# A change to a kernel

A Trainium2 kernel in raw Bass. Each change is traced through the code before it is run; then its result is given, and at the end why.

## The inputs

From the reference program:

~~~python
D_MODEL = 1024
BATCH = 1
SEQ = 512
DEPTH = 1
MEM_LEN = 256
H_MEM = 4
MEM_HD = 128
MEM_WIDTH = H_MEM * MEM_HD
Q_BLOCK = 128
H_MLA = 8
MLA_NOPE = 64
MLA_ROPE = 32
MLA_V = 64
Q_LORA = 384
KV_LORA = 256
ROPE_THETA = 10000.0
MLA_WIDTH = H_MLA * MLA_V
H_FOX = 8
FOX_HD = 64
FOX_WIDTH = H_FOX * FOX_HD
MIX_WIDTH = MLA_WIDTH + FOX_WIDTH
IN_SIZES = (Q_LORA, KV_LORA, MLA_ROPE, FOX_WIDTH, FOX_WIDTH, FOX_WIDTH, H_FOX)
IN_COLS = Q_LORA + KV_LORA + MLA_ROPE + 3 * FOX_WIDTH + H_FOX
D_FF = -(-(8 * D_MODEL) // (3 * 256)) * 256
EPS = 1e-6
kernel_name = "hymba_style_mla_fox_hybrid"
_drawn_inputs = setup_inputs
def setup_inputs(seed: int = 0) -> dict:
    key = jax.random.key(seed)
    ks = jax.random.split(key, 24)
    def dense(k, shape, fan_in):
        return jax.random.normal(k, shape, jnp.float32) * (fan_in ** -0.5)
    def gain(k, shape):
        return 1.0 + 0.02 * jax.random.normal(k, shape, jnp.float32)
    return {
        "x": jax.random.normal(ks[0], (BATCH, SEQ, D_MODEL), jnp.float32),
        "mem": jax.random.normal(ks[1], (BATCH, MEM_LEN, D_MODEL), jnp.float32),
        "mix_norm_g": gain(ks[2], (DEPTH, D_MODEL)),
        "w_in": dense(ks[3], (DEPTH, D_MODEL, IN_COLS), D_MODEL),
        "cq_norm_g": gain(ks[4], (DEPTH, Q_LORA)),
        "ckv_norm_g": gain(ks[5], (DEPTH, KV_LORA)),
        "w_uq": dense(ks[6], (DEPTH, Q_LORA, H_MLA * (MLA_NOPE + MLA_ROPE)), Q_LORA),
        "w_ukv": dense(ks[7], (DEPTH, KV_LORA, H_MLA * (MLA_NOPE + MLA_V)), KV_LORA),
        "forget_bias": jax.random.uniform(ks[8], (DEPTH, H_FOX), jnp.float32, 2.0, 6.0),
        "mla_out_g": gain(ks[9], (DEPTH, MLA_WIDTH)),
        "fox_out_g": gain(ks[10], (DEPTH, FOX_WIDTH)),
        "w_out": dense(ks[11], (DEPTH, MIX_WIDTH, D_MODEL), MIX_WIDTH),
        "mem_q_norm_g": gain(ks[12], (DEPTH, D_MODEL)),
        "mem_kv_norm_g": gain(ks[13], (DEPTH, D_MODEL)),
        "w_mq": dense(ks[14], (DEPTH, D_MODEL, MEM_WIDTH), D_MODEL),
        "w_mkv": dense(ks[15], (DEPTH, D_MODEL, 2 * MEM_WIDTH), D_MODEL),
        "w_mo": dense(ks[16], (DEPTH, MEM_WIDTH, D_MODEL), MEM_WIDTH),
        "ffn_norm_g": gain(ks[17], (DEPTH, D_MODEL)),
        "w_gate": dense(ks[18], (DEPTH, D_MODEL, D_FF), D_MODEL),
        "w_up": dense(ks[19], (DEPTH, D_MODEL, D_FF), D_MODEL),
        "w_down": dense(ks[20], (DEPTH, D_FF, D_MODEL), D_FF),
        "final_norm_g": gain(ks[21], (D_MODEL,)),
    }
def setup_inputs(seed=0):
    import zlib
    import numpy as np
    out = dict(_drawn_inputs(seed))
    spreads = {}
    factors = {'cq_norm_g': 5.555,
     'ckv_norm_g': 3.524,
     'mla_out_g': 5.284,
     'fox_out_g': 5.096,
     'mem_q_norm_g': 8.0,
     'mem_kv_norm_g': 8.0,
     'ffn_norm_g': 5.162,
     'final_norm_g': 2.74}
    for name, (base, spread) in spreads.items():
        noise = np.random.default_rng([zlib.crc32(name.encode()), seed]).standard_normal(out[name].shape)
        drawn = base * np.exp(spread * noise) if base else spread * noise
        out[name] = __import__('jax').numpy.asarray(drawn.astype(out[name].dtype))
    for name, factor in factors.items():
        out[name] = (out[name] * factor).astype(out[name].dtype)
    return out
~~~

## The kernel

This version passes the check below. Parts that the changes do not touch are left out, as marked.

~~~python
from contextlib import ExitStack
import numpy as np
import concourse.bass as bass
from concourse import mybir
F32 = mybir.dt.float32
F32R = mybir.dt.float32r
BF16 = mybir.dt.bfloat16
ALU = mybir.AluOpType
ACT = mybir.ActivationFunctionType
AX = mybir.AxisListType
P = 128
D = 1024
SEQ = 512
MEM = 256
NT = SEQ // P
NM = MEM // P
KD = D // P
NH = 8
HD = 64
ROPE = 32
QK = HD + ROPE
Q_LORA = 384
KV_LORA = 256
CQ, CKV = Q_LORA // P, KV_LORA // P
H_MEM = 4
MEM_HD = 128
D_FF = 2816
NF = D_FF // P
HALF = 512
EPS = 1e-6
SLOT = 1024
TILE_ORDER = (3, 2, 0, 1)
RAW = 3
SPLIT = 2
MLA_SCALE = float(QK) ** -0.5
FOX_SCALE = float(HD) ** -0.5
MEM_SCALE = float(MEM_HD) ** -0.5
MASKED = 1e30
P_OFF = [0, 128, 384, 768]
P_COLS = 1280
NC_LAT = CQ + CKV
RF = ROPE + NH
MEMT_SLOT = (0, 6)
MEM_SQUARE_SLOT = 3
SLOTS = 3
def fitted(fam):
    plan = {}
    names, first = [("cT", c) for c in range(NC_LAT - 1)], 0
    if fam == 1:
        names, first = [("mk", h) for h in range(H_MEM)], 8 * SLOTS - 4 * H_MEM
        for m in range(NM):
            for half in range(2):
                plan[MEMT_SLOT[m] + half] = (("memT", m, half), 3)
    room, n = 8 * SLOTS - first, 4 * len(names)
    plan.update({first + q * room // n: (names[q // 4], q % 4) for q in range(n)})
    return plan
C_CQ, C_CKV, C_ROPE, C_QF, C_KF, C_VF, C_F = 0, 384, 640, 672, 1184, 1696, 2208
MEM_STEPS = ([("mq", 0), ("mq", 1), ("MS", 0), ("mq", 2), ("MPT", 0), ("MS", 1), ("mq", 3), ("MPV", 0), ("MPT", 1),
              ("MS", 2), ("MPV", 1), ("mo", 0, 0, 0), ("mo", 0, 0, 1), ("MPT", 2), ("MS", 3), ("MPV", 2),
              ("mo", 0, 0, 2), ("mo", 0, 0, 3), ("MPT", 3), ("MPV", 3)]
             + [("mo", 0, 2, t) for t in range(NT)] + [("mo", 1, k, t) for t in range(NT) for k in (0, 2)])
OUT_BANKS = [(4, 5, 7, 0), (1, 2, 3, 6)] * 2
class Banks:
    def __init__(self):
        self.turns = [0] * 8
        self.hi_turns = [0] * 8
        self.use = {}
    def add(self, key, bank, split=False):
        self.turns[bank] += 1
        if split:
            self.hi_turns[bank] += 1
        self.use[key] = (bank, self.turns[bank], self.hi_turns[bank])
def plan_banks():
    bk = Banks()
    for t in range(NT):
        for half in range(2):
            bk.add(("xT", t, half), 2 * t + half, True)
    for t in range(NT):
        bk.add(("vf", t), t, True)
    bk.add(("rf",), 4)
    for t in range(NT):
        bk.add(("qf", t), 4 + t)
    bk.add(("rft",), 0)
    bk.add(("cum",), 0)
    for t in range(NT):
        bk.add(("kf", t), t)
    s_turn = [0]
    def attention(heads):
        first, last = heads[0], heads[-1]
        plan = fitted(first // NH)
        def scores(g, i):
            bk.add(("S", g, i), s_turn[0] % 2)
            if i == 2:
                bk.use[("S", g, 0)] = bk.use[("S", g, 2)]
            s_turn[0] += 1
        def transposed(g, part):
            bk.add(("PT", g, part), (2, 3, 6)[part], True)
        def qkt(g):
            bk.add(("QT", g), 4, True)
            bk.add(("KT", g), 5, True)
        def fit(g, slot):
            name, quarter = plan.get((g - first) * SLOTS + slot, (None, 0))
            if name and (quarter == 0 or name[0] == "memT"):
                bk.add(name, 7, True)
        qkt(first)
        for g in heads:
            scores(g, 3)
            scores(g, 2)
            fit(g, 0)
            if g < last:
                qkt(g + 1)
            if g > first + 1:
                bk.add(("PV", g - 2), 6, True)
            if g > first:
                transposed(g - 1, 0)
            scores(g, 1)
            fit(g, 1)
            if g > first:
                transposed(g - 1, 1)
                transposed(g - 1, 2)
            fit(g, 2)
        bk.add(("PV", last - 1), 6, True)
        if first == 0:
            bk.add(("cT", NC_LAT - 1), 7, True)
        else:
            for t in range(NT):
                bk.add(("out", 0, t), OUT_BANKS[0][t])
        for part in range(3):
            transposed(last, part)
        bk.add(("PV", last), 6, True)
    attention(list(range(NH)))
    bk.add(("cssq",), 7)
    for t in range(NT):
        for n in range(2):
            bk.add(("uq", t, n), 2 * t + n)
    for t in range(NT):
        for n in range(2):
            bk.add(("ukv", t, n), 2 * t + n, True)
    bk.add(("ssq", 0), 6)
    attention(list(range(NH, 2 * NH)))
    for stage in range(1, 4):
        if stage == 2:
            bk.add(("ssq", 1), 4)
        for t in range(NT):
            bk.add(("out", stage, t), OUT_BANKS[stage][t])
    for m in range(NM):
        bk.add(("mv", m), m, True)
    for t in range(NT):
        for half in range(2):
            bk.add(("h1T", t, half), (2 * t + half + 2) % 8, True)
    for step in MEM_STEPS:
        if step[0] == "mq":
            bk.add(step, 4 + step[1], True)
        elif step[0] == "MS":
            for u in range(2):
                bk.add(("MS", step[1], u), u)
        elif step[0] == "MPT":
            for j in range(NM):
                bk.add(("MPT", step[1], j), 2 + j, True)
        elif step[0] == "MPV":
            bk.add(step, 2, True)
        elif step[0] == "mo" and step[2] == 0:
            bk.add(("mo", step[1], step[3]), 4 * (1 - step[1]) + step[3])
    for t in range(NT):
        for half in range(2):
            bk.add(("h2T", t, half), (2 * t + half) % 8, True)
    for f in range(NF):
        bk.add(("gate", f), 2 * (f % 4))
        bk.add(("up", f), 2 * (f % 4) + 1)
    for t in range(NT):
        for n in range(2):
            bk.add(("down", t, n), 2 * t + n)
    return bk.use
def build(nc, a, out):
    use = plan_banks()
    with ExitStack() as ctx:
        def sb(name, shape, dt=F32):
            return ctx.enter_context(nc.sbuf_tensor(name, shape, dt))
        def sem(name):
            return ctx.enter_context(nc.semaphore(name))
        w_raw = sb("w_raw", [P, RAW, SLOT])
        w_hi = sb("w_hi", [P, SPLIT, SLOT], F32R)
        w_lo = sb("w_lo", [P, SPLIT, SLOT], F32R)
        xt_hi = sb("xt_hi", [P, KD, SEQ], F32R)
        xt_lo = sb("xt_lo", [P, KD, SEQ], F32R)
        resid = sb("resid", [P, NT, D])
        work = sb("work", [P, 2, D])
        nat = sb("nat", [P, 2 * NT * NH * QK])
        arena = sb("arena", [P, NF * 2 * HALF], F32R)
        ident = sb("ident", [P, P])
        ident_bf = sb("ident_bf", [P, P], BF16)
        mask_bf = sb("mask_bf", [P, P], BF16)
        upto = sb("upto", [P, P])
        ones = sb("ones", [P, P])
        rope_tab = sb("rope_tab", [P, 2, NT, ROPE])
        rope_a = sb("rope_a", [P, NT, ROPE])
        rope_b = sb("rope_b", [P, NT, ROPE])
        krf = sb("krf", [P, NT, ROPE + NH])
        kro = sb("kro", [P, NT, ROPE])
        fbias = sb("fbias", [P, NH])
        fz = sb("fz", [P, NT, NH])
        fa = sb("fa", [P, NT, NH])
        fe = sb("fe", [P, NT, NH])
        fl = sb("fl", [P, NT, NH])
        logf = sb("logf", [P, NT, NH])
        g_out = sb("g_out", [P, NH])
        g_lat = sb("g_lat", [P, NC_LAT])
        q_scale = sb("q_scale", [P, NT])
        NNORM = 4 + 4 + 4 + 8 + 2 + 4 + 4 + 4
        ssq = sb("ssq", [P, NNORM])
        msq = sb("msq", [P, NNORM])
        rstd = sb("rstd", [P, NNORM])
        neg_half = sb("neg_half", [P, 4])
        neg_max = sb("neg_max", [P, 2 * NH, NT])
        row_sum = sb("row_sum", [P, 2 * NH, NT])
        row_inv = sb("row_inv", [P, 2 * NH, NT])
        resid_flat = resid[:, :, :].rearrange("p t n -> p (t n)")
        work_flat = work[:, :, :].rearrange("p t n -> p (t n)")
        nat_q = nat[:, 0:NT * NH * QK].rearrange("p (t h c) -> p t h c", t=NT, h=NH)
        nat_k = nat[:, NT * NH * QK:].rearrange("p (t h c) -> p t h c", t=NT, h=NH)
        g_mix = nat[:, 0:D]
        x_rows = [work[:, 0, :], work[:, 1, :], nat[:, D:2 * D], nat[:, 2 * D:3 * D]]
        lat_acc = resid_flat[:, 2560:3584].rearrange("p (f n) -> p f n", f=2)
        lat_tmp = resid_flat[:, 3584:4096]
        mem_row = resid_flat[:, 2560:3584]
        q_cos, q_sin = (resid_flat[:, i * NT * NH * ROPE:(i + 1) * NT * NH * ROPE].rearrange(
            "p (t h c) -> p t h c", t=NT, h=NH) for i in range(2))
        rf_t = resid_flat[0:RF, 0:SEQ]
        sq_acc = work_flat[:, 0:HALF]
        g_memkv = [resid_flat[:, 3584:4096], work_flat[:, HALF:2 * HALF]]
        sq_tmp = work_flat[:, 2 * HALF:4 * HALF].rearrange("p (f n) -> p f n", f=2)
        h_rows = [work[:, 0, :], work[:, 1, :], nat[:, 0:D], nat[:, D:2 * D]]
        g_memq, g_ffn, g_final = (nat[:, 2048 + i * D:3072 + i * D] for i in range(3))
        silu_buf = nat[:, 0:2 * HALF].rearrange("p (s n) -> p s n", s=2)
        h_buf = nat[:, 2 * HALF:4 * HALF].rearrange("p (s n) -> p s n", s=2)
        def region(start, *dims):
            n = int(np.prod(dims))
            ap = arena[:, start:start + n]
            if len(dims) == 2:
                ap = ap.rearrange("p (a b) -> p a b", a=dims[0])
            return ap
        qt_hi, qt_lo, kt_hi, kt_lo = (region(i * 1024, 2, HALF) for i in range(4))
        pt_hi, pt_lo = region(4096, 2, P_COLS), region(6656, 2, P_COLS)
        ct_hi, ct_lo = region(9216, NC_LAT, HALF), region(11776, NC_LAT, HALF)
        vm_hi, vm_lo = xt_hi[:, 0:4, :], xt_lo[:, 0:4, :]
        vf_hi, vf_lo = region(14336, NT, HALF), region(16384, NT, HALF)
        of_hi, of_lo = region(18432, NT, HALF), region(20480, NT, HALF)
        om_hi, om_lo = vf_hi, vf_lo
        mt_hi, mt_lo = (x[:, 4:8, :].rearrange("p a (b n) -> p (a b) n", b=2) for x in (xt_hi, xt_lo))
        mem_junk = [region(start, 1, D)[:, 0, :] for start in (6656, 12288)]
        mk_hi, mk_lo = region(9216, H_MEM, MEM), region(10240, H_MEM, MEM)
        mv_hi, mv_lo = region(11264, NM, HALF), region(12288, NM, HALF)
        mq_hi, mq_lo = region(0, H_MEM, HALF), region(2048, H_MEM, HALF)
        mp_hi, mp_lo = region(18432, 4, HALF), region(20480, 4, HALF)
        mo_hi, mo_lo = region(14336, H_MEM, HALF), region(16384, H_MEM, HALF)
        ht_hi, ht_lo = region(0, NF, HALF), region(NF * HALF, NF, HALF)
        bank = [ctx.enter_context(nc.psum_tensor(f"bank{i}", [P, HALF], F32)) for i in range(8)]
        bank_full = [sem(f"bank_full{i}") for i in range(8)]
        bank_hi = [sem(f"bank_hi{i}") for i in range(8)]
        bank_free = [sem(f"bank_free{i}") for i in range(8)]
        x_loaded = [sem(f"x_loaded{t}") for t in range(NT)]
        x_again = sem("x_again")
        consts_loaded = sem("consts_loaded")
        g_mix_loaded = sem("g_mix_loaded")
        mem_loaded = [sem(f"mem_loaded{m}") for m in range(NM)]
        late_loaded = sem("late_loaded")
        w_loaded = [sem(f"w_loaded{i}") for i in range(RAW)]
        w_hi_done = sem("w_hi_done")
        w_lo_done = sem("w_lo_done")
        w_used = sem("w_used")
        consts_made = sem("consts_made")
        nat_cleared = sem("nat_cleared")
        ssq_ready = sem("ssq_ready")
        rstd_ready = sem("rstd_ready")
        xn_ready = sem("xn_ready")
        forget_z = sem("forget_z")
        forget_l = sem("forget_l")
        logf_ready = sem("logf_ready")
        krope_nat = sem("krope_nat")
        max_ready = sem("max_ready")
        exp_done = sem("exp_done")
        inv_ready = sem("inv_ready")
        probs_ready = sem("probs_ready")
        sq_ready = sem("sq_ready")
        sq_added = sem("sq_added")
        lat_sq_ready = sem("lat_sq_ready")
        lat_sq_added = sem("lat_sq_added")
        q_scale_ready = sem("q_scale_ready")
        qrope_nat = sem("qrope_nat")
        resid_done = sem("resid_done")
        silu_done = sem("silu_done")
        h_done = sem("h_done")
        h_hi_done = sem("h_hi_done")
        h_lo_done = sem("h_lo_done")
        stored = sem("stored")
        act_chain = sem("act_chain")
        dve_chain = sem("dve_chain")
        pool_chain = sem("pool_chain")
        def rows(w):
            return w.rearrange("(k p) n -> p k n", p=P)
        slabs = []
        def slab(key, *pieces):
            slabs.append((key, pieces))
# ... lines 304 to 337 left out
        NS = len(slabs)
# ... lines 339 to 368 left out
        def slab_cols(n):
            return slabs[n][1][0][0] * slabs[n][1][0][1]
        def split_of(key, k, c0, c1):
            n = number[key]
            width = slabs[n][1][0][1]
            s = slice(k * width + c0, k * width + c1)
            return w_hi[:, n % SPLIT, s], w_lo[:, n % SPLIT, s]
        N_X, N_CQ, N_CKV, N_OUT, N_MEM, N_H1, N_H2, N_H3 = 0, 4, 8, 12, 20, 22, 26, 30
        def ssq_step(col):
            return col + 1 if col < N_CQ else col - 15
        def norm_step(col):
            if col < N_CQ:
                return col + 1
            steps = {N_CQ: 5, N_CKV: 6, N_MEM: 7, N_OUT: 8, N_MEM + 1: 9, N_OUT + 4: 10}
            return steps[col] if col in steps else col - 11
        XN_X, XN_MEM, XN_H1, XN_H2, XN_H3 = 0, 4, 8, 12, 16
        def score_col(i):
            return 3 * P if i == 0 else 0
        def squares_added(g):
            return 3 * (g // NH) + (g % NH) // 2
        block = ctx.enter_context(nc.Block())
        @block.sync
        def _(sp):
            def load_slab(n):
                key, pieces = slabs[n]
                slot = n % RAW
                if n >= RAW:
                    sp.wait_ge(w_lo_done, n - RAW + 1)
                for kk, width, c0, c1, src in pieces:
                    dst = w_raw[:, slot, 0:kk * width].rearrange("p (k n) -> p k n", k=kk)[:, :, c0:c1]
                    if isinstance(src, tuple):
                        dst = dst[:, 4 * src[0]:4 * src[0] + 4, :]
                        src = src[1]
                    sp.dma_start(dst, src).then_inc(w_loaded[slot], 16)
# ... lines 403 to 410 left out
            sp.dma_start(g_out[:, 0:4], a["fox_out_g"][0].rearrange("(c p) -> p c", p=P),
                         allow_slow_non_contiguous=True).then_inc(consts_loaded, 16)
            sp.dma_start(g_out[:, 4:8], a["mla_out_g"][0].rearrange("(c p) -> p c", p=P),
                         allow_slow_non_contiguous=True).then_inc(consts_loaded, 16)
            for g, name, n in ((g_lat[:, 0:CQ], "cq_norm_g", CQ), (g_lat[:, CQ:], "ckv_norm_g", CKV)):
                sp.dma_start(g, a[name][0].rearrange("(c p) -> p c", p=P),
                             allow_slow_non_contiguous=True).then_inc(consts_loaded, 16)
            def load_mem(m):
                sp.dma_start(mem_row, a["mem"][0, m * P:(m + 1) * P, :]).then_inc(mem_loaded[m], 16)
# ... lines 420 to 439 left out
            sp.dma_start(g_final, a["final_norm_g"].partition_broadcast(P)).then_inc(late_loaded, 16)
            b, n_turn, _ = use[("PT", 2 * NH - 1, 2)]
            sp.wait_ge(bank_full[b], n_turn)
            sp.dma_start(resid[:, :, :], a["x"][0].rearrange("(t p) n -> p t n", p=P)).then_inc(x_again, 16)
# ... lines 444 to 465 left out
            def link(ins):
                chain[0] += 1
                ins.then_inc(pool_chain, 1)
                pool.wait_ge(pool_chain, chain[0])
            def make_rstd(col, width, dim):
                if N_CQ <= col < N_MEM:
                    b, n, _ = use[("cssq",) if col < N_OUT else ("ssq", (col - N_OUT) // 4)]
                    pool.wait_ge(bank_free[b], n)
                else:
                    pool.wait_ge(ssq_ready, ssq_step(col))
                c = slice(col, col + width)
                link(pool.tensor_scalar(msq[:, c], ssq[:, c], 1.0 / dim, EPS, ALU.mult, ALU.add))
                pool.tensor_tensor(rstd[:, c], msq[:, c], neg_half[:, 0:width], ALU.pow).then_inc(rstd_ready, 1)
# ... lines 479 to 487 left out
            def normalise(g, i):
                pool.wait_ge(inv_ready, 3 * g + {3: 1, 2: 2, 0: 2, 1: 3}[i])
                s = (g % 2) * P_COLS + P_OFF[i]
                p = resid_flat[:, s:s + P * (i + 1)]
                pool.tensor_scalar(p, p, row_inv[:, g, i:i + 1], None, ALU.mult).then_inc(probs_ready, 1)
            def add_squares(g):
                pair = (g % NH) // 2
                if g % 2 == 0 or pair == 0:
                    return
                pool.wait_ge(sq_ready, g + 1)
                n = squares_added(g)
                if n > 1:
                    pool.wait_ge(sq_added, n - 1)
                pool.tensor_tensor(sq_acc, sq_acc, sq_tmp[:, pair % 2, :], ALU.add).then_inc(sq_added, 1)
            def add_latent_squares(c):
                if c in (0, CQ):
                    return
                pool.wait_ge(lat_sq_ready, c + 1)
                if c > 1:
                    pool.wait_ge(lat_sq_added, 1)
                if c > CQ:
                    pool.wait_ge(lat_sq_added, 2)
                acc = lat_acc[:, 0 if c < CQ else 1, :]
                pool.tensor_tensor(acc, acc, lat_tmp, ALU.add).then_inc(lat_sq_added, 1)
# ... lines 512 to 540 left out
        def _(act):
            chain = [0]
            def full(key):
                b, n, _ = use[key]
                act.wait_ge(bank_full[b], n)
                return b
            def take_hi(key, dst, rows_=slice(0, P), cols=slice(0, HALF), scale=1.0, view=None):
                b = full(key)
                src = bank[b][rows_, cols]
                if view:
                    src = view(src)
                act.activation(dst, src, ACT.Copy, scale=scale).then_inc(bank_hi[b], 1)
            def summed(key):
                b, n, _ = use[key]
                act.wait_ge(bank_free[b], n)
            def split_slab(n):
                if n >= NS:
                    return
                cols = slab_cols(n)
                act.wait_ge(w_loaded[n % RAW], loads_upto[n])
                if n >= SPLIT:
                    act.wait_ge(*released[n - SPLIT])
                act.activation(w_hi[:, n % SPLIT, 0:cols], w_raw[:, n % RAW, 0:cols], ACT.Copy).then_inc(w_hi_done, 1)
            def square_rows(src, junk, col):
                act.activation(junk, src, ACT.Square, accum_out=ssq[:, col:col + 1]).then_inc(ssq_ready, 1)
            def take_transposed_half(name, t, half, hi):
                take_hi((name, t, half), hi[:, 4 * half:4 * half + 4, t * P:(t + 1) * P],
                        view=lambda s: s.rearrange("p (c n) -> p c n", c=4))
            def take_transposed(name, t, hi):
                for half in range(2):
                    take_transposed_half(name, t, half, hi)
            def eat(key):
                if number[key] >= 1:
                    split_slab(number[key] + 1)
# ... lines 575 to 612 left out
            def exp_scores(g, i):
                b, n, _ = use[("S", g, i)]
                act.wait_ge(max_ready, 4 * g + {3: 1, 2: 3, 0: 3, 1: 4}[i])
                s = (g % 2) * P_COLS + P_OFF[i]
                w, c = P * (i + 1), score_col(i)
                ins = act.activation(resid_flat[:, s:s + w], bank[b][:, c:c + w], ACT.Exp, scale=-1.0,
                                     bias=neg_max[:, g, i:i + 1], accum_out=row_sum[:, g, i:i + 1])
                if i != 2:
                    ins.then_inc(bank_free[b], 1)
            def pt_hi_half(g, part):
                lo, hi = ((0, 512), (512, 1024), (1024, 1280))[part]
                take_hi(("PT", g, part), pt_hi[:, g % 2, lo:hi], cols=slice(0, hi - lo))
            def attention(first, last, o_hi):
                def qk_hi(g):
                    take_hi(("QT", g), qt_hi[0:QK, g % 2, :], rows_=slice(0, QK))
                    take_hi(("KT", g), kt_hi[0:QK, g % 2, :], rows_=slice(0, QK))
# ... lines 629 to 642 left out
                def fit(g, slot):
                    n = (g - first) * SLOTS + slot
                    name, quarter = plan.get(n, (None, 0))
                    if name and name[0] == "memT":
                        take_transposed_half(*name, mt_hi)
                    elif name:
                        fit_product(name, quarter)
                    if first and n == MEM_SQUARE_SLOT:
                        act.wait_ge(mem_loaded[1], 16)
                        square_rows(mem_row, mem_junk[1], N_MEM + 1)
# ... lines 653 to 691 left out
                else:
                    for k in (4, 6):
                        eat(("out", 0, k))
                for part in range(3):
                    pt_hi_half(last, part)
                head_out(last)
            def take_ssq(fam):
                b = full(("ssq", fam))
                act.activation(ssq[:, N_OUT + 4 * fam:N_OUT + 4 * fam + 4], bank[b][:, 0:4],
                               ACT.Copy).then_inc(bank_free[b], 1)
# ... lines 702 to 775 left out
            def act_ffn(f):
                b, n, _ = use[("gate", f)]
                act.wait_ge(bank_full[b], n)
                if f >= 2:
                    act.wait_ge(h_done, f - 1)
                act.activation(silu_buf[:, f % 2, :], bank[b][:, :], ACT.Silu).then_inc(silu_done, 1)
                act.wait_ge(h_done, f + 1)
                act.activation(ht_hi[:, f, :], h_buf[:, f % 2, :], ACT.Copy).then_inc(h_hi_done, 1)
# ... lines 784 to 796 left out
        def _(dve):
            chain = [0]
            def link(ins):
                chain[0] += 1
                ins.then_inc(dve_chain, 1)
                dve.wait_ge(dve_chain, chain[0])
            def take_lo(key, dst, hi, rows_=slice(0, P), cols=slice(0, HALF), scale=None, view=None):
                b, n, m = use[key]
                dve.wait_ge(bank_hi[b], m)
                src = bank[b][rows_, cols]
                if view:
                    src = view(src)
                if scale is None:
                    dve.tensor_tensor(dst, src, hi.bitcast(F32), ALU.subtract).then_inc(bank_free[b], 1)
                else:
                    dve.scalar_tensor_tensor(dst, src, scale, hi.bitcast(F32), ALU.mult,
                                             ALU.subtract).then_inc(bank_free[b], 1)
            def split_slab(n):
                if n >= NS:
                    return
                cols = slab_cols(n)
                dve.wait_ge(w_hi_done, n + 1)
                dve.tensor_tensor(w_lo[:, n % SPLIT, 0:cols], w_raw[:, n % RAW, 0:cols],
                                  w_hi[:, n % SPLIT, 0:cols].bitcast(F32), ALU.subtract).then_inc(w_lo_done, 1)
            def eat(key):
                if number[key] >= 1:
                    split_slab(number[key] + 1)
            def norm_rows(dst, src, col, gain):
                dve.wait_ge(rstd_ready, norm_step(col))
                return dve.scalar_tensor_tensor(dst, src, rstd[:, col:col + 1], gain, ALU.mult, ALU.mult)
            def take_transposed_half(name, t, half, hi, lo):
                s = (slice(None), slice(4 * half, 4 * half + 4), slice(t * P, (t + 1) * P))
                take_lo((name, t, half), lo[s], hi[s], view=lambda x: x.rearrange("p (c n) -> p c n", c=4))
            def take_transposed(name, t, hi, lo):
                for half in range(2):
                    take_transposed_half(name, t, half, hi, lo)
# ... lines 833 to 876 left out
            def negated_max(g, i):
                b, n, _ = use[("S", g, i)]
                dve.wait_ge(bank_full[b], n)
                c = score_col(i)
                dve.tensor_reduce(neg_max[:, g, i:i + 1], bank[b][:, c:c + P * (i + 1)], AX.X,
                                  ALU.min).then_inc(max_ready, 1)
            def invert(g, i):
                b, n, _ = use[("S", g, i)]
                dve.wait_ge(bank_free[b], n)
                c = slice(0, 3, 2) if i == 2 else slice(i, i + 1)
                dve.reciprocal(row_inv[:, g, c], row_sum[:, g, c]).then_inc(inv_ready, 1)
            def pt_lo_half(g, part):
                lo, hi = ((0, 512), (512, 1024), (1024, 1280))[part]
                take_lo(("PT", g, part), pt_lo[:, g % 2, lo:hi], pt_hi[:, g % 2, lo:hi], cols=slice(0, hi - lo))
            def attention(first, last, o_hi, o_lo):
                def qk_lo(g):
                    r = slice(0, QK)
                    take_lo(("QT", g), qt_lo[r, g % 2, :], qt_hi[r, g % 2, :], rows_=r)
                    take_lo(("KT", g), kt_lo[r, g % 2, :], kt_hi[r, g % 2, :], rows_=r)
                def head_out(g):
                    r = slice(HD * (g % 2), HD * (g % 2) + HD)
                    c = (g % NH) // 2
                    take_lo(("PV", g), o_lo[r, c, :], o_hi[r, c, :], rows_=r, scale=g_out[r, g // 2:g // 2 + 1])
                plan = fitted(first // NH)
                def fit(g, slot):
                    n = (g - first) * SLOTS + slot
                    name, quarter = plan.get(n, (None, 0))
                    if name and name[0] == "memT":
                        take_transposed_half(*name, mt_hi, mt_lo)
                    elif name:
                        fit_product(name, quarter)
                    if first and n == MEM_SQUARE_SLOT + 1:
                        norm_memory(1)
                def fit_product(name, quarter):
                    if quarter == 3:
                        c = name[1]
                        if name[0] == "mk":
                            take_lo(name, mk_lo[:, c, :], mk_hi[:, c, :], cols=slice(0, MEM))
                        else:
                            take_lo(name, ct_lo[:, c, :], ct_hi[:, c, :], scale=g_lat[:, c:c + 1])
# ... lines 917 to 946 left out
                else:
                    for k in (4, 6):
                        eat(("out", 0, k))
                for part in range(3):
                    pt_lo_half(last, part)
                head_out(last)
            def norm_memory(m):
                for h in range(2):
                    s = slice(h * HALF, (h + 1) * HALF)
                    norm_rows(mem_row[:, s], mem_row[:, s], N_MEM + m, g_memkv[h]).then_inc(xn_ready, 1)
# ... lines 957 to 1050 left out
            def dve_ffn(f):
                b, n, _ = use[("up", f)]
                bg = use[("gate", f)][0]
                dve.wait_ge(bank_full[b], n)
                dve.wait_ge(silu_done, f + 1)
                if f >= 2:
                    dve.wait_ge(h_lo_done, f - 1)
                    dve.wait_ge(h_hi_done, f - 1)
                dve.tensor_tensor(h_buf[:, f % 2, :], bank[b][:, :], silu_buf[:, f % 2, :], ALU.mult).then_inc(h_done, 1)
                dve.wait_ge(h_hi_done, f + 1)
                dve.tensor_tensor(ht_lo[:, f, :], h_buf[:, f % 2, :], ht_hi[:, f, :].bitcast(F32),
                                  ALU.subtract).then_inc(h_lo_done, 1)
# ... lines 1063 to 1086 left out
        def _(pe):
            def claim(key):
                b, n, _ = use[key]
                if n > 1:
                    pe.wait_ge(bank_free[b], n - 1)
                return b
            def ready(key):
                b, n, _ = use[key]
                pe.wait_ge(bank_free[b], n)
            def product(dst, a_hi, a_lo, b_hi, b_lo, first, last):
                pe.matmul(dst, a_hi, b_hi, start=first, stop=False, skip_group_check=True)
                pe.matmul(dst, a_hi, b_lo, start=False, stop=False, skip_group_check=True)
                return pe.matmul(dst, a_lo, b_hi, start=False, stop=last, skip_group_check=True)
            def slab_ready(key):
                pe.wait_ge(w_lo_done, number[key] + 1)
            def transpose_half(name, t, half, src):
                b = claim((name, t, half))
                for c in range(4):
                    mm = pe.transpose(bank[b][:, c * P:(c + 1) * P],
                                      src[:, (4 * half + c) * P:(4 * half + c + 1) * P], ident[:, :])
                mm.then_inc(bank_full[b], 1)
            def transpose_rows(name, t, src):
                for half in range(2):
                    transpose_half(name, t, half, src)
# ... lines 1111 to 1134 left out
            def in_projection(name, tile_ready=None, after_first=None):
                tokens_times_weights([(name, k) for k in range(0, KD, 2)], lambda t, n: (name, t), xt_hi, xt_lo,
                                     HALF, list(range(KD)), tile_ready=tile_ready, after_first=after_first)
            def transposed_ready(name, t):
                ready((name, t, 0))
                ready((name, t, 1))
# ... lines 1141 to 1151 left out
            def rf_transposes():
                ready(("rf",))
                b = claim(("rft",))
                for t in range(NT):
                    mm = pe.transpose(bank[b][:, RF * t:RF * (t + 1)], rf_t[:, t * P:(t + 1) * P], ident[0:RF, 0:RF])
                mm.then_inc(bank_full[b], 1)
# ... lines 1158 to 1160 left out
            for t in range(NT):
                for u in range(t + 1):
                    mm = pe.matmul(bank[b][:, t * NH:(t + 1) * NH], upto[:, :] if u == t else ones[:, :],
                                   logf[:, u, :], start=(u == 0), stop=(u == t), skip_group_check=True)
            mm.then_inc(bank_full[b], 1)
            in_projection("kf")
            def weights_times_tokens(key, chunks, cols, rhs_hi, rhs_lo, where=slice(0, SEQ)):
                b = use[key][0]
                for k in chunks:
                    wh, wl = split_of(key, k, 0, P)
                    mm = product(bank[b][:, cols], wh, wl, rhs_hi[:, k, where], rhs_lo[:, k, where], k == 0,
                                 k == KD - 1)
                return mm
            def attention(first, last, v_hi, v_lo):
                def qk_transposes(g):
                    h = g % NH
                    for name, src in (("QT", nat_q), ("KT", nat_k)):
                        b = claim((name, g))
                        for t in range(NT):
                            mm = pe.transpose(bank[b][0:QK, t * P:(t + 1) * P], src[:, t, h, :], ident[:, :])
                        mm.then_inc(bank_full[b], 1)
                def scores(g, *tiles):
# ... lines 1183 to 1186 left out
                    for i in tiles:
# ... lines 1188 to 1190 left out
                        product(bank[b][:, c:c + w], qt_hi[0:QK, g % 2, q], qt_lo[0:QK, g % 2, q],
                                kt_hi[0:QK, g % 2, k], kt_lo[0:QK, g % 2, k], True, False)
                        mm = pe.matmul(bank[b][:, c + i * P:c + w], ident_bf[:, :], mask_bf[:, :], start=False,
                                       stop=True, skip_group_check=True)
                    mm.then_inc(bank_full[b], 1)
                def probs_transposes(g, part):
                    if part == 0:
                        pe.wait_ge(probs_ready, 4 * (g + 1))
                    b = claim(("PT", g, part))
                    blocks = (((0, 0), (1, 0), (2, 0), (3, 0)), ((1, 1), (2, 1), (3, 1), (3, 3)),
                              ((2, 2), (3, 2)))[part]
                    for n, (i, j) in enumerate(blocks):
                        s = (g % 2) * P_COLS + P_OFF[i] + j * P
                        mm = pe.transpose(bank[b][:, n * P:(n + 1) * P], resid_flat[:, s:s + P], ident[:, :])
                    mm.then_inc(bank_full[b], 1)
                def values(g):
                    b = claim(("PV", g))
                    c = (g % NH) // 2
                    for part in range(3):
                        ready(("PT", g, part))
                    for j, s in enumerate((0, 512, 1024, 896)):
                        w = SEQ - P * j
                        vs = slice(c * P, (c + 1) * P)
                        mm = product(bank[b][:, P * j:SEQ], v_hi[:, j, vs], v_lo[:, j, vs],
                                     pt_hi[:, g % 2, s:s + w], pt_lo[:, g % 2, s:s + w], j == 0, j == NT - 1)
                    mm.then_inc(bank_full[b], 1)
                plan = fitted(first // NH)
                def fit(g, slot):
                    name, quarter = plan.get((g - first) * SLOTS + slot, (None, 0))
                    if not name:
                        return
                    if name[0] == "memT":
                        if name[2] == 0:
                            pe.wait_ge(xn_ready, XN_MEM + 2 * (name[1] + 1))
                        transpose_half(*name, mem_row)
                        return
                    fit_product(name, quarter)
# ... lines 1228 to 1264 left out
                else:
                    out_projection(0)
                for part in range(3):
                    probs_transposes(last, part)
                values(last)
            def out_projection(stage):
                fam = stage // 2
                tokens_times_weights([("out", stage, k) for k in ((4, 6) if stage < 2 else (0, 2))],
                                     lambda t, n: ("out", stage, t), *((of_hi, of_lo), (om_hi, om_lo))[fam],
                                     HALF, [0, 1, 2, 3])
            def sum_over_features(b, col, squares):
                for t in range(NT):
                    mm = pe.matmul(bank[b][:, col + t:col + t + 1], squares[:, t * P:(t + 1) * P], ones[:, 0:1],
                                   start=True, stop=True)
                return mm
            def sum_squares(fam):
                b = claim(("ssq", fam))
                pe.wait_ge(sq_added, 3 * (fam + 1))
                sum_over_features(b, 0, sq_acc).then_inc(bank_full[b], 1)
# ... lines 1284 to 1290 left out
            def latents_ready(t):
                if t == 0:
                    for c in range(NC_LAT):
                        ready(("cT", c))
                if t == NT - 1:
                    b = claim(("cssq",))
                    pe.wait_ge(lat_sq_ready, NC_LAT)
                    pe.wait_ge(lat_sq_added, NC_LAT - 2)
                    sum_over_features(b, 0, lat_acc[:, 0, :])
                    sum_over_features(b, 4, lat_acc[:, 1, :]).then_inc(bank_full[b], 1)
# ... lines 1301 to 1335 left out
            def with_all_tokens(key, name=None):
                if name is None:
                    weights_times_tokens(key, range(KD), slice(0, SEQ), xt_hi, xt_lo
                                         ).then_inc(bank_full[use[key][0]], 1)
                    return
                for half in range(2):
                    transposed_ready(name, 2 * half)
                    transposed_ready(name, 2 * half + 1)
                    s = slice(256 * half, 256 * half + 256)
                    mm = weights_times_tokens(key, range(KD), s, xt_hi, xt_lo, where=s)
                mm.then_inc(bank_full[use[key][0]], 1)
            for step in MEM_STEPS:
# ... lines 1348 to 1352 left out
                elif kind == "MS":
                    ready(("mq", h))
                    ready(("mk", h))
                    for u in range(2):
                        b = claim(("MS", h, u))
                        for i in range(2):
                            q = slice((2 * u + i) * P, (2 * u + i + 1) * P)
                            mm = product(bank[b][:, i * MEM:(i + 1) * MEM], mq_hi[:, h, q], mq_lo[:, h, q],
                                         mk_hi[:, h, :], mk_lo[:, h, :], True, True)
                        mm.then_inc(bank_full[b], 1)
                elif kind == "MPT":
# ... lines 1364 to 1399 left out
            def claim_gate(f):
                if f >= 4:
                    pe.wait_ge(silu_done, f - 3)
                    pe.wait_ge(h_done, f - 3)
# ... lines 1404 to 1421 left out
            def down(k, t):
                ts = slice(t * P, (t + 1) * P)
                for n in range(2):
                    b = use[("down", t, n)][0]
                    mm = product(bank[b][:, :], ht_hi[:, k, ts], ht_lo[:, k, ts],
                                 *split_of(("down", k), 0, n * HALF, (n + 1) * HALF), k == 0, k == NF - 1)
                    if k == NF - 1:
                        mm.then_inc(bank_full[b], 1)
                    elif t == (1 if k == 0 else NT - 1) and n == 1:
                        mm.then_inc(w_used, 1)
# ... lines 1432 to 1450 left out
_INS = ["x", "mem", "mix_norm_g", "w_in", "cq_norm_g", "ckv_norm_g", "w_uq", "w_ukv", "forget_bias", "mla_out_g",
        "fox_out_g", "w_out", "mem_q_norm_g", "mem_kv_norm_g", "w_mq", "w_mkv", "w_mo", "ffn_norm_g", "w_gate",
        "w_up", "w_down", "final_norm_g"]
def rope_tables():
    inv = (1.0 / (np.float32(10000.0) ** (np.arange(0, ROPE, 2, dtype=np.float32) / np.float32(ROPE)))).astype(np.float32)
    ang = np.arange(SEQ, dtype=np.float32)[:, None] * inv[None, :]
    cos, sin = np.cos(ang).astype(np.float32), np.sin(ang).astype(np.float32)
    both = [np.concatenate([m, m], axis=1) for m in (cos, sin)]
    return np.stack(both)
def kernel(**inputs):
# ... lines 1461 to 1466 left out
    for name in _INS + ["rope"]:
        v = _np.ascontiguousarray(inputs[name]) if name != "rope" else rope_tables()
        arrays[f"in_{name}_dram"] = v
        aps[name] = nc.dram_tensor(f"in_{name}_dram", v.shape, _mybir.dt.from_np(v.dtype), kind="ExternalInput").ap()
    out = nc.dram_tensor("out_0_dram", (1, SEQ, D), _mybir.dt.float32, kind="ExternalOutput").ap()
# ... lines 1472 to 1475 left out
~~~

## The check

Each version is built for the chip and then run in the instruction-level simulator with its race detector on. The run must end, and the outputs must be finite and agree with the reference within bounds. A version can fail by a data race, a semaphore race, a deadlock, NaN or inf, wrong values, a read of memory that it has not written, or a refusal by the build. The simulator fills memory that was never written with NaN and refuses most reads of bytes that still belong to an earlier tile.

## Change 1, to the kernel above

~~~diff
--- before.py
+++ after.py
@@ -59,7 +59,7 @@
               ("MS", 2), ("MPV", 1), ("mo", 0, 0, 0), ("mo", 0, 0, 1), ("MPT", 2), ("MS", 3), ("MPV", 2),
               ("mo", 0, 0, 2), ("mo", 0, 0, 3), ("MPT", 3), ("MPV", 3)]
              + [("mo", 0, 2, t) for t in range(NT)] + [("mo", 1, k, t) for t in range(NT) for k in (0, 2)])
-OUT_BANKS = [(4, 5, 7, 0), (1, 2, 3, 6)] * 2
+OUT_BANKS = [(4, 7, 0, 1), (2, 3, 5, 6)] * 2
 class Banks:
     def __init__(self):
         self.turns = [0] * 8
@@ -94,7 +94,7 @@
                 bk.use[("S", g, 0)] = bk.use[("S", g, 2)]
             s_turn[0] += 1
         def transposed(g, part):
-            bk.add(("PT", g, part), (2, 3, 6)[part], True)
+            bk.add(("PT", g, part), (2, 3, 5)[part], True)
         def qkt(g):
             bk.add(("QT", g), 4, True)
             bk.add(("KT", g), 5, True)
~~~

### Trace

1. The hunks, in order.
 - `OUT_BANKS` goes from (4,5,7,0),(1,2,3,6) to (4,7,0,1),(2,3,5,6), repeated twice. It moves the PSUM banks of `("out", stage, t)` and their turn numbers on `bank_full` and `bank_free`.
 - `transposed` puts `("PT", g, 2)` in bank 5 instead of 6. It moves turns and hi turns of banks 5 and 6.
 No shape or SBUF range changes.

2. Bank 5 during attention. The plan gives KT(0). Trip g=0 adds KT(1), and trip g=1 adds KT(2), then PT(0,2). Trip g=2 adds KT(3), then PT(1,2). The last trip of family 0, g=7, adds only PT(6,2), and the tail adds PT(7,2). Every entry has `split=True`, so each turn also has a hi turn. One `take_hi` raises `bank_hi[5]` and one `take_lo` raises `bank_free[5]`. `claim` waits for `bank_free[b] >= n - 1`, so KT(3) overwrites only after DVE has taken PT(0,2).

3. Could that new wait close a circle? KT(g+1) now needs PT(g-2,2) taken. PE issued that PT in trip g-1, before trip g's scores, so its data does not depend on KT(g+1). A circle needs ACT or DVE to place a wait that depends on KT(g+1), or on PE work behind it, ahead of the PT(g-2,2) take. Their attention loops are partly left out. PV(g-2), right after KT(g+1) in the plan, already needs all three PT(g-2) parts through `ready`, which bounds how late those takes may come but does not settle their order against KT(g+1). This remains an open risk, with no printed line showing a reversed order.

4. Bank 6 is now PV alone inside attention. PV(g-1) waits for the free of PV(g-2), from `head_out`'s `take_lo`. `values` itself calls `ready(("PT", g, part))` for three parts, using the banks in `use`. Losing the shared bank therefore does not remove the wait that protects `pt_hi` and `pt_lo`.

5. Partial partitions in bank 5. KT writes rows 0:96, and PT writes all 128 partitions by transpose. Reads of KT use `rows_=slice(0, QK)`, and PT part 2 reads columns 0:256, exactly the two blocks written. No accumulating matmul depends on old bits there; PV in bank 6 starts with j == 0 over 0:512.

6. Stage 0 output is planned before the last PT parts. Its banks 4,7,0,1 are disjoint from PT's 2,3,5 and PV's 6. Bank 5 had to leave this tuple, and it did. Otherwise PT(15,2) would wait for out(0,1), whose residual input waits for PT(15,2).

7. Bank 1 is new in stage 0. `s_turn` for head 15 is 45, 46, 47, giving banks 1, 0, 1. Thus out(0,3) waits for S(15,1), freed by `exp_scores(15, 1)`. The scores belong to head 15's ordinary trip, before the tail's `eat(("out", 0, k))`; the exact ACT line is left out. `invert` waits on that same free turn, and later increments on bank 1 cannot reduce it. Bank 7 is needed by t=1 after the final `mk` product, which slot 23 finishes in the loop.

8. The residual reload looks up `use[("PT", 15, 2)]` and waits on `bank_full[5]` at its own turn. PE completes its matmuls in program order, as the Trainium skill's TensorE page says, so that increment covers the earlier probability transposes too. The DMA cannot overwrite `resid_flat` while they read it.

9. Stage 1 takes 2,3,5,6, whose previous users are PT(15,0..2) and PV(15). Each is freed by one DVE take. Stage 2 reuses 4,7,0,1 after stage 0 is consumed, with ssq(1) in bank 4 between them and freed by `take_ssq`. Stage 3 reuses stage 1's banks.

10. After the outputs, mv(0), mv(1) wait for out(2,2), out(2,3), where before they waited for out(2,3) and out(3,0): earlier. h1T(0) in banks 2,3 waits for out(3,0), out(3,1). h1T(1) in 4,5 now also waits for out(3,2). Would DVE consume out(3,2) too late? The old h1T(0) in bank 3 already needed out(3,2), so that consumption precedes the first h1T take. h1T(2) in bank 6 still needs out(3,3).

11. Family 0's tail followed by uq: uq(2,1) takes bank 5 after PT(7,2), and uq(3,0) takes bank 6 after PV(7). ssq(0) follows the ukv turn on bank 6. Counts come from `use`, so claims and takes agree.

12. The riskiest new access is KT(g+1) over PT(g-2,2) in bank 5; `pe.wait_ge(bank_free[b], n - 1)` closes the race. A deadlock from a hidden ACT or DVE order is the remaining possibility. The two tuples were moved consistently, and no printed line shows a fault, so a pass is forecast.

Verdict before the run: it passes the check (chance of passing: 80 in 100).

### Result

The version passed the check.

## Why change 1 passed

A near version deadlocked:

~~~text
DeadlockException: Deadlock detected!
simulate(): machine quiescent with 14 timeline(s) still parked — deadlock:
  Core 0: ACT waits for PE, PE waits for DVE, DVE waits for ACT.
  Core 0: ACT is stuck at I-1156 (Activation, kernel.py:552): bank_full5 (Sem105) is 36 and must be >= 37. PE I-4644 (Matmult, kernel.py:1204) would add 1, but comes 1 instruction after I-4643, where PE is stuck; 11 more instructions would add to it.
  Core 0: PE is stuck at I-4643 (Matmult, kernel.py:1204): bank_free5 (Sem121) is 35 and must be >= 36. DVE I-2227 (TensorTensor, kernel.py:810) would add 1, but DVE is stuck at it; 6 more instructions would add to it.
[cut]
~~~

From that version to this one:

~~~diff
--- before.py
+++ after.py
@@ -60,5 +60,5 @@
               ("mo", 0, 0, 2), ("mo", 0, 0, 3), ("MPT", 3), ("MPV", 3)]
              + [("mo", 0, 2, t) for t in range(NT)] + [("mo", 1, k, t) for t in range(NT) for k in (0, 2)])
-OUT_BANKS = [(4, 5, 7, 0), (1, 2, 3, 6)] * 2
+OUT_BANKS = [(4, 7, 0, 1), (2, 3, 5, 6)] * 2
 class Banks:
     def __init__(self):
~~~

The fragile place is the tail of the second attention family. `bk.add(("out", 0, t), OUT_BANKS[0][t])` runs before the last `transposed(last, part)`, so stage 0 must stay off the PT and PV banks. Here stage 0 uses 4, 7, 0, 1, while PT uses 2, 3, 5 and PV uses 6.

The near version kept `OUT_BANKS = [(4, 5, 7, 0), (1, 2, 3, 6)] * 2` with bank 5 shared. Counting from `plan_banks`, out(0,1) was then bank 5's turn 36 and PT(15,2) its turn 37. The message agrees: PE needs `bank_free5` 36 and finds 35, and ACT needs `bank_full5` 37 and finds 36. DVE I-2227 is likely the `take_lo` of PT(15,2), which waits for ACT's high part. The message does not name its tile. The printed DVE tail puts `pt_lo_half(last, part)` after the `eat` calls. The residual reload also waits for PT(15,2) to be full. The lines that consume out(0,1) are left out; if they need that reload, as step 6 says, freeing out(0,1) first was closed off as well.

With the new tuples, PT(15,2) is bank 5's turn 36. Its claim needs turn 35, PT(14,2), already taken. Out(1,2) follows as turn 37. The deciding rule comes from the code: `claim` waits for the bank's previous turn to be freed.

On a chip. No chip run of this version is shown, and a pass in the simulator leaves that open.

The trace in hindsight. The forecast was right. Step 6 decided it: "Otherwise PT(15,2) would wait for out(0,1)" is the near version's deadlock. The recounts in steps 7, 9 and 11 hold, including score turns 45, 46, 47 on banks 1, 0, 1.

Step 10 overreaches in "that consumption precedes the first h1T take". The old bank 3 claim was for h1T(0,1), the second half; h1T(0,0) used bank 2 and needed out(3,1). The new bank 5 claim, h1T(1,1), comes later than both, so the conclusion stands.

Step 3 left the KT order open because the ACT and DVE loops are left out, and step 7 rested on the omitted ACT line. The simulator pass settles both doubts for deadlock there. Step 12 ranked the KT reuse above the tail, where the near version actually hung.

To carry over. When PSUM banks are reassigned among stages that overlap, list the turns of each moved bank at the seam. Check that no claim waits for a tile whose consumer comes later on its queue, or needs the claiming tile itself.
